# A change to a kernel

A Trainium2 kernel in Tile for eight cores. Each change is traced through the code before it is run; then its result is given, and at the end why.

## The inputs

From the reference program:

~~~python
D_MODEL = 1024
BATCH = 1
SEQ = 256
DEPTH = 2
GRID_W = 64
CTX_LEN = 256
N_MOD = 9
D_FF = 2816
NA_HEADS = 8
NA_HEAD_DIM = 64
NA_WIDTH = NA_HEADS * NA_HEAD_DIM
NA_KH = 8
NA_KW = 16
POOL_WINDOWS = (2, 4, 8, 16)
POOL_GROUPS = len(POOL_WINDOWS)
POOL_WIDTH = D_MODEL - NA_WIDTH
POOL_GROUP_DIM = POOL_WIDTH // POOL_GROUPS
EVEN_IN_WIDTH = 3 * NA_WIDTH + POOL_WIDTH
EVEN_MIX_WIDTH = NA_WIDTH + POOL_WIDTH
CONV_WIDTH = D_MODEL
CONV_K = 3
N_EVEN = (DEPTH + 1) // 2
N_ODD = DEPTH // 2
RMS_EPS = 1e-6
NEG_INF = -1e30
kernel_name = "hybrid_natten_pool_shortconv_dit"
_drawn_inputs = setup_float32
def setup_float32(seed: int = 0) -> dict:
    key = jax.random.key(0)
    ks = jax.random.split(key, 18)
    D = D_MODEL
    def nrm(k, shape, s):
        return jax.random.normal(k, shape, jnp.float32) * s
    return {
        "x": nrm(ks[0], (BATCH, SEQ, D), 1.0),
        "c": nrm(ks[1], (BATCH, D), 1.0),
        "ctx": nrm(ks[2], (BATCH, CTX_LEN, D), 1.0),
        "c_ctx": nrm(ks[3], (D,), 1.0),
        "mod_w": nrm(ks[4], (DEPTH, D, N_MOD * D), 0.5 * D ** -0.5),
        "mod_b": nrm(ks[5], (DEPTH, N_MOD * D), 0.01),
        "norm_g": 1.0 + nrm(ks[6], (DEPTH, 3, D), 0.02),
        "ffn_w13": nrm(ks[7], (DEPTH, 2, D, 2 * D_FF), D ** -0.5),
        "ffn_w2": nrm(ks[8], (DEPTH, 2, D_FF, D), D_FF ** -0.5),
        "even_w_in": nrm(ks[9], (N_EVEN, D, EVEN_IN_WIDTH), D ** -0.5),
        "even_w_out": nrm(ks[10], (N_EVEN, EVEN_MIX_WIDTH, D), EVEN_MIX_WIDTH ** -0.5),
        "na_rpb": nrm(ks[11], (N_EVEN, NA_HEADS, 2 * NA_KH - 1, 2 * NA_KW - 1), 0.1),
        "pool_w": nrm(ks[12], (N_EVEN, POOL_GROUPS, POOL_GROUP_DIM, POOL_GROUP_DIM), POOL_GROUP_DIM ** -0.5),
        "pool_scale": 1.0 + nrm(ks[13], (N_EVEN, POOL_WIDTH), 0.1),
        "conv_w_in": nrm(ks[14], (N_ODD, D, 3 * CONV_WIDTH), D ** -0.5),
        "conv_w": nrm(ks[15], (N_ODD, CONV_K, CONV_WIDTH), CONV_K ** -0.5),
        "conv_w_out": nrm(ks[16], (N_ODD, CONV_WIDTH, D), CONV_WIDTH ** -0.5),
        "final_g": 1.0 + nrm(ks[17], (D,), 0.02),
    }
def setup_float32(seed=0):
    import zlib
    import numpy as np
    out = dict(_drawn_inputs(seed))
    spreads = {}
    factors = {'mod_b': 3.06, 'norm_g': 3.816, 'na_rpb': 8.0, 'final_g': 2.892}
    for name, (base, spread) in spreads.items():
        noise = np.random.default_rng([zlib.crc32(name.encode()), seed]).standard_normal(out[name].shape)
        drawn = base * np.exp(spread * noise) if base else spread * noise
        out[name] = jnp.asarray(drawn.astype(out[name].dtype))
    for name, factor in factors.items():
        out[name] = (out[name] * factor).astype(out[name].dtype)
    return out
def setup_inputs():
    return {k: jnp.asarray(v).astype(jnp.bfloat16) for k, v in setup_float32(0).items()}
~~~

## The kernel

This version passes the check below. Parts that the changes do not touch are left out, as marked.

~~~python
import numpy as np
import ml_dtypes
from concourse import bass, mybir
BF = mybir.dt.bfloat16
F32 = mybir.dt.float32
FP = mybir.dt.float16
I32 = mybir.dt.int32
ACT = mybir.ActivationFunctionType
ALU = mybir.AluOpType
AX = mybir.AxisListType
ALL = ("core_a", "core_b", "hbm")
EPS = 1e-6
NEG = -1e30
HID = 352
RA, RB, RC = -3.334410949664985, 4.997395048512424, 0.37551865
MW = [128, 128, 96]
def input_shard_spec():
    return {
        "ffn_w2": (None, None, ALL, None),
        "na_rpb": (None, ALL, None, None),
        "pool_w": (None, ("core_a", "core_b"), "hbm", None),
        "pool_scale": (None, ("core_a", "core_b")),
        "conv_w": (None, None, ALL),
        "conv_w_out": (None, ALL, None),
    }
# ... lines 26 to 52 left out
def kernel(tc, ins, outs):
    nc = tc.nc
    out = outs[0]
    V, S, G, T, Q = nc.vector, nc.scalar, nc.gpsimd, nc.tensor, nc.sync
# ... lines 57 to 59 left out
    scr = nc.dram_tensor("rpb_scratch", [7, 128], BF)
# ... lines 61 to 66 left out
    ):
        rcv = [cm.tile([128, 1024], BF, name=f"rcv{i}") for i in range(8)]
        hnb = [cm.tile([128, 8, 8, 16], FP, name=f"hn{i}") for i in range(10)]
        mdr = [cm.tile([128, 24, 2], F32, name=f"mdr{i}") for i in range(6)]
        fin = [cm.tile([128, 1024], BF, name=f"fin{i}") for i in range(2)]
# ... lines 72 to 75 left out
        with tc.manual_schedule(engines=engines), tc.collective(replica_groups=groups, shared_outs=shared, sems=56) as cc:
            nsem = [0]
            def bcast(dst, src, **kw):
                sem = cc.sems[nsem[0]]
                nsem[0] += 1
                inc = cc.remote_dma_broadcast_einops(dst, src, remote_sem=sem, **kw)
                cc.wait_inc(sem, inc, acquire=[dst])
            def psum(tag, shape, dt=F32):
                return pp.tile(shape, dt, name="ps_" + tag, tag=tag)
            scrg = nc.dram_tensor("gate_scratch", [6, 1024], FP)
            rowsB = wk.tile([120, 128], BF, name="rowsB", bufs=1)
            G.dma_start(out=rowsB[0:72, :], in_=ins["mod_b"][0].rearrange("(k p) -> k p", p=128))
            G.dma_start(out=rowsB[72:120, :], in_=ins["norm_g"].rearrange("l g (k p) -> (l g k) p", p=128))
            rrow = wk.tile([7, 128], BF, name="rrow", bufs=1)
# ... lines 90 to 92 left out
            base = cm.tile([128, 656], BF, name="base")
            rowsA = wk.tile([16, 128], BF, name="rowsA", bufs=1)
# ... lines 95 to 98 left out
            mw00 = mwp.tile([128, 8, 384], BF, name="mw", tag="mw")
# ... lines 100 to 103 left out
            xin = wk.tile([64, 1024], BF, name="xin", bufs=1)
# ... lines 105 to 111 left out
            def load_mw(l, g):
                t = mwp.tile([128, 8, 384], BF, name="mw", tag="mw")
                v = ins["mod_w"][l].rearrange("(k p) n -> p k n", p=128)
                mwt[l, g] = t
                return [Q.dma_start(out=t[:], in_=v[:, :, bass.ds(pid * 384 + 3072 * g, 384)])]
            def after(inst, *loads):
                for load in loads:
                    for d in load():
                        tc.add_manual_dep(
                            d.ins, inst.ins.name,
                            mybir.DependencyInfo(mybir.DependencyClass.Sync, mybir.DependencyReason.DATA),
                            reason="load window")
            w13t, w2t = {}, {}
            def load_ffn(l, i):
                t = wp.tile([128, 8, 2 * HID], BF, name=f"w13_{l}{i}")
                v = ins["ffn_w13"][l, i].rearrange("(k p) n -> p k n", p=128)
                u = wp.tile([128, 3, 1024], BF, name=f"w2_{l}{i}")
                w = ins["ffn_w2"][l, i]
                w13t[l, i], w2t[l, i] = t, u
                return (
                    lambda: [Q.dma_start(out=t[:, :, 0:HID], in_=v[:, :, bass.ds(pid * HID, HID)])],
                    lambda: [Q.dma_start(out=t[:, :, HID:2 * HID], in_=v[:, :, bass.ds(pid * HID + 2816, HID)])],
                    lambda: [Q.dma_start(out=u[:, 0:2, :], in_=w[0:256].rearrange("(j p) n -> p j n", p=128)),
                             Q.dma_start(out=u[0:96, 2, :], in_=w[256:352])],
                    lambda: [Q.dma_start(out=u[:, 0:2, :], in_=w[0:256].rearrange("(j p) n -> p j n", p=128))],
                    lambda: [Q.dma_start(out=u[0:96, 2, :], in_=w[256:352])],
                )
            ldf = {(l, i): load_ffn(l, i) for l in range(2) for i in range(2)}
            ev = ins["even_w_in"][0].rearrange("(k p) n -> p k n", p=128)
            wkq = wp.tile([128, 8, 128], BF, name="wkq")
            wvu = wp.tile([128, 8, 128], BF, name="wvu")
            wcomb = wp.tile([128, 1024], BF, name="wcomb")
            wop = wp.tile([128, 1024], BF, name="wop")
            pq = Q.snap(pid // 2)
            pmat = wp.tile([128, 2, 256], BF, name="pmat")
            pw = wp.tile([64, 128], BF, name="pw")
            def load_kq():
                return [Q.dma_start(out=wkq[:, :, 0:64], in_=ev[:, :, bass.ds(pid * 64 + 512, 64)]),
                        Q.dma_start(out=wkq[:, :, 64:128], in_=ev[:, :, bass.ds(pid * 64, 64)])]
            def load_vu():
                return [Q.dma_start(out=wvu[:, :, 0:64], in_=ev[:, :, bass.ds(pid * 64 + 1024, 64)]),
                        Q.dma_start(out=wvu[:, :, 64:128], in_=ev[:, :, bass.ds(pid * 64 + 1536, 64)])]
            def load_eout():
                return [
                    Q.dma_start(out=pw[:], in_=ins["pool_w"][0, 0]),
                    Q.dma_start(out=wop[:], in_=ins["even_w_out"][0, bass.ds(pq * 128 + 512, 128), :]),
                    Q.dma_start(out=wcomb[0:64, :], in_=ins["even_w_out"][0, bass.ds(pid * 64, 64), :]),
                    Q.dma_start(out=pmat[:],
                                in_=pool_c[bass.ds(pq, 1), :, :].rearrange("o (j p) n -> p (o j) n", p=128)),
                ]
            wcv = wp.tile([128, 8, 3, 128], BF, name="wcv")
            cv = ins["conv_w_in"][0].rearrange("(k p) n -> p k n", p=128)
            wco = wp.tile([128, 1024], BF, name="wco")
            def load_cv(j):
                return lambda: [Q.dma_start(out=wcv[:, :, j, :], in_=cv[:, :, bass.ds(pid * 128 + 1024 * j, 128)])]
            def load_wco():
                return [Q.dma_start(out=wco[:], in_=ins["conv_w_out"][0])]
            ones = cm.tile([128, 128], BF, name="ones")
            V.memset(ones[:], 1.0 / 1024.0)
            one1 = cm.tile([128, 64], BF, name="one1")
            V.memset(one1[:], 1.0)
            identf = cm.tile([128, 128], F32, name="identf")
            V.tensor_copy(identf[:], ident)
            identh = cm.tile([128, 128], FP, name="identh")
            V.tensor_copy(identh[:], ident)
            pA = psum("m", [128, 16], BF)
            T.transpose(pA[:], rowsA[:], ident[0:16, 0:16])
            scf = cm.tile([128, 8, 2], F32, name="scf")
            S.activation(scf[:].rearrange("p k s -> p s k"), pA[:].rearrange("p (s k) -> p s k", s=2), ACT.Silu)
            S.preload_act_table(ACT.Sqrt)
            sc = cm.tile([128, 8, 2, 2], BF, name="sc")
            V.tensor_copy(sc[:, :, 0, :], scf[:])
            V.tensor_tensor(sc[:, :, 1, :], scf[:], sc[:, :, 0, :], ALU.subtract)
            md = {}
            def warm(n, tag="ab2"):
                w = psum(tag, [128, 512])
                for _ in range(n):
                    T.matmul(w[:], lhsT=ident, rhs=base[:, 0:512], start=True, stop=True)
            def mods(l, g):
                t = mwt[l, g]
                pm = psum("m", [128, 3, 2, 2])
                for j in range(3):
                    for k in range(8):
                        T.matmul(pm[:, j], lhsT=t[:, k, j * 128:(j + 1) * 128], rhs=sc[:, k],
                                 start=k == 0, stop=k == 7)
                pay = wk.tile([128, 3, 2], F32, name="mpay", tag="mpay")
                r = V.tensor_reduce(pay[:], pm[:].rearrange("p j h s -> p j s h"), AX.X, ALU.add)
                i = l * 3 + g
                bcast(mdr[i][:], pay[:], repeat="R p j s -> S p (R j) s")
                return r
            def mods_in(l, g):
                i = l * 3 + g
                m = cm.tile([128, 24, 2], F32, name=f"md{i}")
                bsrc = (colB if l == 0 else colC)[:, 24 * g:24 * g + 24]
                V.tensor_tensor(m[:], mdr[i][:], bsrc.unsqueeze(2).to_broadcast([128, 24, 2]), ALU.add)
                n = 2 if (l == 0 and g < 2) else 1
                gs = cm.tile([128, 2, 8], F32, name=f"gs{i}")
                for s in range(n):
                    V.scalar_tensor_tensor(gs[:, s, :], m[:, 8:16, s], 1.0, gcol(l, g), ALU.add, ALU.mult)
                gt = cm.tile([128, 8], FP, name=f"gt{i}")
                V.tensor_scalar(gt[:], m[:, 16:24, 0], 1.0 if g == 1 else 0.5, None, ALU.mult)
                md[l, g] = (gs, m, gt)
            grows, w2g = {}, {}
            def gate_t(l, g, tag):
                i = l * 3 + g
                pT = psum(tag, [8, 128], FP)
                T.transpose(pT[:], md[l, g][2][:], identh[:])
                t = wk.tile([8, 128], FP, name="gT", tag="gT")
                V.tensor_copy(t[:], pT[:])
                Q.dma_start(out=scrg[i].rearrange("(k p) -> k p", p=128), in_=t[:])
            def gate_load(l, g):
                grows[l, g] = wk.tile([128, 1024], FP, name="grow", tag="grow")
                return [Q.dma_start(out=grows[l, g][:], in_=bass.AP(scrg, (l * 3 + g) * 1024, [[0, 128], [1, 1024]]))]
            def fold_w2(l, i, js=range(3)):
                u = w2t[((0, 0), (0, 1), (0, 0))[2 * l + i - 1]][:].bitcast(FP)
                w2g[l, i] = u
                for j in js:
                    V.tensor_tensor(u[0:MW[j], j, :], w2t[l, i][0:MW[j], j, :], grows[l, 2 * i][0:MW[j], :], ALU.mult)
            def bk(ap):
                return ap.unsqueeze(2).to_broadcast([128, 8, 16])
            def rstd_sqrt(v, n, P=128):
                q = wk.tile([P, n], F32, name="nq", tag=f"nq{n}")
                S.activation(q[:], v, ACT.Sqrt, scale=RC * RC)
                r = wk.tile([P, n], F32, name="nr", tag=f"nr{n}")
                V.reciprocal(r[:], q[:])
                return r
            def rstd(v, n, P=128, mid=None):
                return rstd_b(*rstd_a(v, n, P), n, P, mid)
            def rstd_a(v, n, P=128):
                y = wk.tile([P, n], F32, name="ny", tag=f"ny{n}")
                V.tensor_scalar(y[:].bitcast(I32), v.bitcast(I32), -0.5, 1597463007.0, ALU.mult, ALU.add)
                a = wk.tile([P, n], F32, name="na", tag=f"na{n}")
                V.tensor_tensor(a[:], y[:], y[:], ALU.mult)
                h = wk.tile([P, n], F32, name="nb", tag=f"nb{n}")
                V.tensor_tensor(h[:], a[:], v, ALU.mult)
                return y, h
            def rstd_b(y, h, n, P=128, mid=None):
                q = wk.tile([P, n], F32, name="nq", tag=f"nq{n}")
                V.scalar_tensor_tensor(q[:], h[:], RA, h[:], ALU.add, ALU.mult)
                if mid:
                    mid()
                r = wk.tile([P, n], F32, name="nr", tag=f"nr{n}")
                V.scalar_tensor_tensor(r[:], q[:], RB, y[:], ALU.add, ALU.mult)
                return r
            nh = [0]
            nr = [0]
            def next_rcv():
                i = nr[0] % 8
                nr[0] += 1
                return rcv[i]
            def a2a(rc, ysb, lo=0, hi=1024):
                bcast(rc[:, lo:hi], ysb[:, lo:hi], rearrange="R (S t) d -> S (R t) d")
            class Chain:
                def __init__(self, rc, x_old, gate, name, tag):
                    self.rc, self.x_old, self.gate, self.name, self.tag = rc, x_old, gate, name, tag
                def res(self, norm=True):
                    if self.gate is not None:
                        self.res_a()
                        self.res_b()
                        return
                    self.keep = norm
                    self.ps = psum(self.tag, [128, 8, 16])
                    T.matmul(self.ps[:].rearrange("p k t -> p (k t)"), lhsT=identf[:],
                             rhs=self.x_old.rearrange("p k t -> p (k t)"), start=True, stop=False)
                    if norm:
                        st = psum("w", [128, 16])
                        self.st = st[:]
                        T.matmul(self.st, lhsT=epsm, rhs=one1[:, 0:16], start=True, stop=False)
                    for k in range(8):
                        T.matmul(self.ps[:, k, :], lhsT=self.rc[:, k * 128:(k + 1) * 128], rhs=sel, start=False, stop=k == 7)
                    self.sq = wk.tile([128, 8, 16], BF, name="sq", tag="sq")
                    S.activation(self.sq[:], self.ps[:], ACT.Square)
                def res_a(self, norm=True):
                    ss = psum(self.tag, [128, 256])
                    ps, self.st = ss[:, 0:128].rearrange("p (k t) -> p k t", k=8), ss[:, 128:144]
                    for k in range(8):
                        T.matmul(ps[:, k, :], lhsT=self.rc[:, k * 128:(k + 1) * 128], rhs=sel, start=True, stop=True)
                    if norm:
                        T.matmul(self.st, lhsT=epsm, rhs=one1[:, 0:16], start=True, stop=False)
                    self.t1 = wk.tile([128, 8, 16], F32, name="t1", tag="t1")
                    V.tensor_tensor(self.t1[:], ps, bk(self.gate), ALU.mult)
                def res_b(self):
                    xn = cm.tile([128, 8, 16], F32, name=self.name)
                    V.tensor_tensor(xn[:], self.t1[:], self.x_old, ALU.add)
                    sq = wk.tile([128, 8, 16], BF, name="sq", tag="sq")
                    S.activation(sq[:], xn[:], ACT.Square)
                    self.x, self.sq = xn, sq
                def scale(self, gcols):
                    self.xg = wk.tile([128, 8, 16], F32, name="xg", tag="xg")
                    if self.gate is not None:
                        V.tensor_tensor(self.xg[:], self.x[:], bk(gcols), ALU.mult)
                        return
                    V.tensor_tensor(self.xg[:], self.ps[:], bk(gcols), ALU.mult)
                    self.x = cm.tile([128, 8, 16], F32, name=self.name)
                    V.tensor_copy(self.x[:], self.ps[:])
                def stat(self):
                    for k in range(8):
                        T.matmul(self.st, lhsT=ones[:], rhs=self.sq[:, k, :], start=False, stop=k == 7)
                def norm_a(self):
                    self.yh = rstd_a(self.st, 16)
                def norm_b(self, shift):
                    return self.modulate(rstd_b(*self.yh, 16), shift)
                def norm(self, shift, root=False):
                    self.stat()
                    return self.modulate((rstd_sqrt if root else rstd)(self.st, 16), shift)
                def modulate(self, r, shift):
                    xr = wk.tile([128, 8, 16], F32, name="xr", tag="xr")
                    V.tensor_tensor(xr[:], self.xg[:], r[:].unsqueeze(1).to_broadcast([128, 8, 16]), ALU.mult)
                    self.z = wk.tile([128, 8, 16], FP, name="z", tag="z", bufs=4)
                    return V.tensor_tensor(self.z[:], xr[:], bk(shift), ALU.add)
                def send(self):
                    return send_hn(self.z[:])
            def send_hn(z):
                i = nh[0] % 10
                nh[0] += 1
                bcast(hnb[i][:], z, repeat="R p k t -> S p R k t")
                return hnb[i]
            def evict_y(y0, y1):
                ysb = wk.tile([128, 1024], BF, name="ysb", tag="ysb", bufs=3)
                rc = next_rcv()
                S.copy(ysb[:, 0:512], y0[:])
                a2a(rc, ysb, 0, 512)
                e = V.tensor_copy(ysb[:, 512:1024], y1[:])
                a2a(rc, ysb, 512, 1024)
                return e, rc
            def ffn(hn, l, i, fill, split=True):
                w13, w2 = w13t[l, i], w2g.get((l, i), w2t[l, i])
                def at(n):
                    for f in fill.get(n, ()):
                        f()
                hs = []
                rc = next_rcv()
                for m in range(3):
                    mp = MW[m]
                    ps = psum(f"ab{m}", [128, 2, 128])
                    for ab in range(2):
                        for k in range(8):
                            T.matmul(ps[0:mp, ab, :], lhsT=w13[:, k, ab * HID + m * 128:ab * HID + m * 128 + mp],
                                     rhs=hn[:, :, k, :], start=k == 0, stop=k == 7)
                        if ab == 0:
                            at(2 * m)
                    at(("p", m))
                    sa = wk.tile([128, 128], F32, name="sa", tag=f"sa{m}")
                    si = S.activation(sa[0:mp, :], ps[0:mp, 0, :], ACT.Silu)
                    if m == 0 and "early" in fill:
                        after(si, *fill["early"])
                    h = wk.tile([128, 128], BF, name="h", tag=f"h{m}")
                    V.tensor_tensor(h[0:mp, :], sa[0:mp, :], ps[0:mp, 1, :], ALU.mult)
                    hs.append(h)
                    at(2 * m + 1)
                ysb = wk.tile([128, 1024], BF, name="ysb", tag="ysb", bufs=3)
                for n in range(2):
                    y = psum(f"y{n}", [128, 512])
                    for m in range(3):
                        mp = MW[m]
                        T.matmul(y[:], lhsT=hs[m][0:mp, :], rhs=w2[0:mp, m, n * 512:(n + 1) * 512],
                                 start=m == 0, stop=m == 2)
                        at(6 + 3 * n + m)
                    e = S.copy(ysb[:, n * 512:(n + 1) * 512], y[:])
                    if split:
                        a2a(rc, ysb, n * 512, (n + 1) * 512)
                if "evict" in fill:
                    after(e, *fill["evict"])
                if not split:
                    a2a(rc, ysb)
                return rc
            pX = [psum(t, [128, 8, 32], BF) for t in ("y1", "y0")]
            for h in (1, 0):
                for k in range(8):
                    T.transpose(pX[h][:, k, :], xin[32 * h:32 * h + 32, k * 128:(k + 1) * 128],
                                ident[32 * h:32 * h + 32, 32 * h:32 * h + 32])
            def mod_block(pm, j):
                for k in range(8):
                    i = T.matmul(pm, lhsT=mw00[:, k, j * 128:(j + 1) * 128], rhs=sc[:, k], start=k == 0, stop=k == 7)
                return i
# ... lines 387 to 389 left out
            pay = wk.tile([128, 3, 2], F32, name="mpay", tag="mpay")
            V.tensor_reduce(pay[:, 0:2], pm[:, 0:2].rearrange("p j h s -> p j s h"), AX.X, ALU.add)
            bcast(mdr[0][:, 0:16], pay[:, 0:2], repeat="R p j s -> S p (R j) s")
            sq4 = wk.tile([128, 4, 8, 16], BF, name="sq4", bufs=1)
            xr4 = cm.tile([128, 4, 8, 16], F32, name="xr4")
# ... lines 395 to 408 left out
            colB = cm.tile([128, 120], F32, name="colB")
            V.tensor_copy(colB[:, 0:72], pB[:, 0:72])
            V.tensor_scalar(colB[:, 72:120], pB[:, 72:120], RC, None, ALU.mult)
            xn4 = wk.tile([128, 4, 8, 16], F32, name="xn4", bufs=1)
            def norm4(c2):
                V.tensor_tensor(xn4[:, 2 * c2:2 * c2 + 2], xr4[:, 2 * c2:2 * c2 + 2],
                                r4[c2][:].rearrange("p (c t) -> p c t", c=2).unsqueeze(2)
                                .to_broadcast([128, 2, 8, 16]), ALU.mult)
            warm(8, "ab1")
            hn0 = [None] * 4
            m = cm.tile([128, 24, 2], F32, name="md0")
            V.tensor_tensor(m[:, 0:16], mdr[0][:, 0:16], colB[:, 0:16].unsqueeze(2).to_broadcast([128, 16, 2]), ALU.add)
            gs = cm.tile([128, 2, 8], F32, name="gs0")
# ... lines 422 to 427 left out
            rowsC = wk.tile([84, 128], BF, name="rowsC", bufs=1)
# ... lines 429 to 432 left out
            for c4 in (2, 3, 0, 1):
                s = c4 // 2
                xg = wk.tile([128, 8, 16], F32, name="xg", tag="xg")
                V.tensor_tensor(xg[:], xn4[:, c4], bk(gs[:, s, :]), ALU.mult)
                z = wk.tile([128, 8, 16], FP, name="z", tag="z", bufs=4)
                zi = V.tensor_tensor(z[:], xg[:], bk(m[:, 0:8, s]), ALU.add)
                if c4 == 2:
                    after(zi, ldf[0, 0][2], lambda: [
                        Q.dma_start(out=mw00[:, :, 256:384], in_=mv[:, :, bass.ds(pid * 128 + 2048, 128)])])
                if c4 == 3:
                    norm4(0)
                hn0[c4] = send_hn(z[:])
            gt = cm.tile([128, 2, 8], F32, name="gt0")
            md[0, 0] = (gs, m, gt)
            def gate_pay():
                mod_block(pm[:, 2], 2)
                V.tensor_reduce(pay[:, 2:3], pm[:, 2:3].rearrange("p j h s -> p j s h"), AX.X, ALU.add)
                bcast(mdr[0][:, 16:24], pay[:, 2:3], repeat="R p j s -> S p (R j) s")
            def gate0():
                V.tensor_tensor(m[:, 16:24], mdr[0][:, 16:24],
                                colB[:, 16:24].unsqueeze(2).to_broadcast([128, 8, 2]), ALU.add)
                V.tensor_scalar(gt[:].rearrange("p s k -> p k s"), m[:, 16:24], 0.5, None, ALU.mult)
            xres = [xr4[:, c4] for c4 in range(4)]
            braw = wk.tile([128, 2, 4, 64], BF, name="braw", bufs=1)
            def load_braw():
                return [Q.dma_start(out=braw[64 * r2:64 * r2 + 64, i],
                                    in_=bass.AP(scr, (2 - 2 * i + r2) * 128, [[1, 64], [128, 4], [1, 64]]))
                        for i in range(2) for r2 in range(2)]
            colC = cm.tile([128, 84], F32, name="colC")
            fg = colC[:, 76:84]
            bias = cm.tile([128, 2, 256], BF, name="bias")
            def small_in():
                pC = psum("w", [128, 84], BF)
                T.transpose(pC[:], rowsC[:], ident[0:84, 0:84])
                V.tensor_copy(colC[:, 0:76], pC[:, 0:76])
                V.tensor_scalar(colC[:, 76:84], pC[:, 76:84], RC, None, ALU.mult)
            def bias_in():
                for i in range(2):
                    V.tensor_tensor(bias[:, i, :], braw[:, i].rearrange("p a b -> p (a b)"), maskc, ALU.add)
            ch = [None] * 4
            hn1 = [None] * 4
            def R(c):
                return lambda: ch[c].res()
            def X(c, lg):
                return lambda: ch[c].scale(md[lg][0][:, c // 2, :])
            def N(c, lg, *loads, root=False):
                return lambda: after(ch[c].norm(md[lg][1][:, 0:8, c // 2], root), *loads)
            def start_chain(c, rc, lg, tag):
                gate = md[lg][2][:, c // 2, :] if lg == (0, 0) else None
                ch[c] = Chain(rc, xres[c], gate, f"{tag}_{c}", "sm"[c % 2])
            fw = {}
            def fold0():
                pP = psum("w", [128, 64], BF)
                T.transpose(pP[:], pw[:], ident[0:64, 0:64])
                fw["t"] = wk.tile([128, 64], BF, name="pwT", bufs=1)
                V.tensor_scalar(fw["t"][:], pP[:], colC[:, 75:76], None, ALU.mult)
            def fold1(n):
                def f():
                    pW = psum("w", [128, 512])
                    T.matmul(pW[64:128, :], lhsT=fw["t"][:], rhs=wop[:, n * 512:(n + 1) * 512], start=True, stop=True)
                    S.copy(wcomb[64:128, n * 512:(n + 1) * 512], pW[64:128, :])
                return f
            lm = lambda l, g: (lambda: load_mw(l, g))
            L1 = (0, 1)
            def S3():
                hn1[3] = ch[3].send()
            rc = ffn(hn0[2], 0, 0, {"evict": [lm(0, 1), load_kq, load_vu], 8: [small_in]}, False)
            start_chain(2, rc, (0, 0), "x1")
            rc = ffn(hn0[3], 0, 0, {1: [gate_pay], 5: [gate0, R(2)], "evict": [load_eout, load_braw]}, False)
            start_chain(3, rc, (0, 0), "x1")
            mods(0, 1)
            rc = ffn(hn0[0], 0, 0, {5: [R(3), lambda: mods_in(0, 1), X(2, L1)], 6: [N(2, L1)],
                                    "evict": [lm(0, 2), ldf[0, 1][0]]}, False)
            start_chain(0, rc, (0, 0), "x1")
            hn1[2] = ch[2].send()
            rc = ffn(hn0[1], 0, 0, {0: [X(3, L1), N(3, L1)], 1: [S3, fold0, lambda: gate_t(0, 1, "w"), lambda: gate_load(0, 1)], 4: [R(0)],
                                    5: [X(0, L1), fold1(0)], 8: [fold1(1)], 7: [N(0, L1)], 10: [bias_in],
                                    "evict": [ldf[0, 1][1], ldf[0, 1][3]]})
            start_chain(1, rc, (0, 0), "x1")
            hn1[0] = ch[0].send()
            kc = cm.tile([64, 4, 128], FP, name="kc")
            vc = cm.tile([128, 4, 64], FP, name="vc")
            qc = cm.tile([64, 2, 128], FP, name="qc")
            uc = cm.tile([128, 2, 64], FP, name="uc")
            order4 = (2, 3, 0, 1)
            def proj_k(c, tag):
                ps = psum(tag, [64, 128])
                for k in range(8):
                    T.matmul(ps[:], lhsT=wkq[:, k, 0:64], rhs=hn1[c][:, :, k, :], start=k == 0, stop=k == 7)
                S.copy(kc[:, c, :], ps[:])
            def proj_q(c, tag):
                ps = psum(tag, [64, 128])
                for k in range(8):
                    T.matmul(ps[:], lhsT=wkq[:, k, 64:128], rhs=hn1[c][:, :, k, :], start=k == 0, stop=k == 7)
                S.mul(qc[:, c, :], ps[:], 0.125)
            vut = {}
            def proj_vu(c, tag, out=True):
                ps = psum(tag, [128, 128])
                n = 128 if c < 2 else 64
                for k in range(8):
                    T.matmul(ps[0:n, :], lhsT=wvu[:, k, 0:n], rhs=hn1[c][:, :, k, :], start=k == 0, stop=k == 7)
                vut[c] = wk.tile([128, 128], FP, name="vut", tag="vut")
                if out:
                    V.tensor_copy(vut[c][0:n], ps[0:n])
                return ps
            def trans_vu(c, tag):
                n = 128 if c < 2 else 64
                pv = psum(tag, [128, 128], FP)
                T.transpose(pv[:, 0:n], vut[c][0:n], identh[0:n, 0:n])
                if c < 2:
                    V.tensor_copy(uc[:, c, :], pv[:, 64:128])
                V.tensor_copy(vc[:, c, :], pv[:, 0:64])
            proj_k(2, "ab0")
            S.preload_act_table(ACT.Sqrt)
            proj_vu(2, "ab1")
            proj_k(3, "ab2")
            proj_vu(3, "m")
            R(1)()
            X(1, L1)()
            trans_vu(2, "w")
            sps = [psum(f"y{i}", [128, 512]) for i in range(2)]
            N(1, L1, ldf[0, 1][4], lm(1, 0), ldf[1, 0][0], root=True)()
            S.preload_act_table(ACT.Exp)
            hn1[1] = ch[1].send()
            trans_vu(3, "w")
            proj_q(0, "ab1")
            proj_k(0, "ab0")
            proj_vu(0, "ab2")
            wcombg = wp.tile([128, 1024], FP, name="wcombg")
            V.tensor_tensor(wcombg[:], wcomb[:], grows[0, 1][:], ALU.mult)
            after(mods(0, 2), ldf[1, 0][1])
            T.matmul(sps[0][:, 256:512], lhsT=qc[:, 0, :], rhs=kc[:, 2:4].rearrange("p c t -> p (c t)"),
                     start=True, stop=True)
            T.matmul(sps[0][:, 0:128], lhsT=anti, rhs=bias[:, 0, 0:128], start=True, stop=False)
            T.matmul(sps[0][:, 0:128], lhsT=qc[:, 0, :], rhs=kc[:, 0, :], start=False, stop=True)
            trans_vu(0, "w")
            nms = wk.tile([128, 3], F32, name="nms", bufs=1)
            V.reduce_max(nms[:, 0:1], sps[0][:, 256:512], AX.X, negate=True)
            V.reduce_max(nms[:, 1:2], sps[0][:, 0:128], AX.X, negate=True)
            proj_k(1, "ab0")
            proj_q(1, "ab1")
            T.matmul(sps[0][:, 128:256], lhsT=anti, rhs=bias[:, 0, 128:256], start=True, stop=False)
            T.matmul(sps[0][:, 128:256], lhsT=qc[:, 0, :], rhs=kc[:, 1, :], start=False, stop=True)
            T.matmul(sps[1][:, 0:256], lhsT=anti, rhs=bias[:, 1, :], start=True, stop=False)
            T.matmul(sps[1][:, 0:256], lhsT=qc[:, 1, :], rhs=kc[:, 0:2].rearrange("p c t -> p (c t)"),
                     start=False, stop=True)
            T.matmul(sps[1][:, 256:512], lhsT=qc[:, 1, :], rhs=kc[:, 2:4].rearrange("p c t -> p (c t)"),
                     start=True, stop=True)
            mix = cm.tile([128, 256], BF, name="mix")
            pes, dgs, pts = [], [], []
            for i in range(2):
                nm = wk.tile([128, 1], F32, name="nm", tag="nm")
                if i == 0:
                    V.reduce_max(nms[:, 2:3], sps[0][:, 128:256], AX.X, negate=True)
                    V.tensor_reduce(nm[:], nms[:], AX.X, ALU.min)
                else:
                    V.reduce_max(nm[:], sps[i][:], AX.X, negate=True)
                pe = wk.tile([128, 512], FP, name="pe", tag="pe")
                sm = wk.tile([128, 1], F32, name="sm", tag="sm")
                S.activation(pe[:], sps[i][:], ACT.Exp, bias=nm[:], scale=1.0, accum_out=sm[:])
                pes.append((pe, sm))
            pvu1 = proj_vu(1, "ab2", False)
            V.tensor_copy(vut[1][:], pvu1[:])
            trans = psum("w", [128, 128], FP)
            T.transpose(trans[:], vut[1][:], identh[:])
            def recip(i):
                rs = wk.tile([128, 1], F32, name="rs", tag="rs")
                V.reciprocal(rs[:], pes[i][1][:])
                dg = wk.tile([128, 128], FP, name="dg", tag="dg")
                V.tensor_scalar(dg[:], ident, rs[:], None, ALU.mult)
                dgs.append(dg)
            def probs(i):
                pt = [psum(t, [128, 2, 128]) for t in (("m", "ab0"), ("ab2", "ab1"))[i]]
                for j in range(4):
                    T.matmul(pt[j // 2][:, j % 2, :], lhsT=pes[i][0][:, j * 128:(j + 1) * 128], rhs=dgs[i][:],
                             start=True, stop=True)
                p = wk.tile([128, 4, 128], FP, name="pts", tag="pts")
                S.copy(p[:, 2:4], pt[1][:])
                pts.append(p)
                return lambda: V.tensor_copy(p[:, 0:2], pt[0][:])
            def attend(i):
                po = psum(("y0", "s")[i], [128, 128])
                for j in (2, 3, 0, 1):
                    T.matmul(po[0:64, :], lhsT=vc[:, j, :], rhs=pts[i][:, j, :], start=j == 2, stop=j == 1)
                V.tensor_copy(mix[0:64, i * 128:(i + 1) * 128], po[0:64, :])
            recip(0)
            V.tensor_copy(uc[:, 1, :], trans[:, 64:128])
            V.tensor_copy(vc[:, 1, :], trans[:, 0:64])
            recip(1)
            ev0 = probs(0)
            ev0()
            pd = psum("y1", [128, 256])
            for j in range(2):
                T.matmul(pd[64:128, :], lhsT=uc[:, j, :], rhs=pmat[:, j, :], start=j == 0, stop=j == 1)
            S.copy(mix[64:128, :], pd[64:128, :])
            ev1 = probs(1)
            attend(0)
            ev1()
            mods_in(0, 2)
            for i in range(2):
                ys = []
                if i == 1:
                    attend(1)
                for n in range(2):
                    y = psum(("m", "ab0", "y0", "y1")[2 * i + n], [128, 512])
                    T.matmul(y[:], lhsT=mix[:, i * 128:(i + 1) * 128], rhs=wcombg[:, n * 512:(n + 1) * 512],
                             start=True, stop=True)
                    ys.append(y)
                xres[i] = ch[i].x[:]
                e, rc = evict_y(*ys)
                start_chain(i, rc, L1, "x2")
                if i == 0:
                    S.preload_act_table(ACT.Sqrt)
            gate_t(0, 2, "ab1")
            L = (0, 2)
            hn = [None, None]
            late = {}
            def N1(lg, *loads, root=False):
                def f():
                    N(1, lg, *loads, root=root)()
                    hn[1] = ch[1].send()
                late["f"] = f
            R(0)()
            X(0, L)()
            mods(1, 0)
            N(0, L, lambda: gate_load(0, 2), ldf[1, 0][2], root=True)()
            hn[0] = ch[0].send()
            R(1)()
            X(1, L)()
            warm(2)
            N1(L, lm(1, 1), root=True)
            late["f"]()
            S.preload_act_table(ACT.Silu)
            warm(6)
            fold_w2(0, 1)
            def S0():
                hn[0] = ch[0].send()
            def ffn_stage(l, i, lg, nx, fa, last, ea, eb):
                rc = ffn(hn[0], l, i, {**fa, 5: [lambda: mods_in(*nx)], 7: [lambda: gate_t(*nx, "m"), lambda: gate_load(*nx)],
                                       "evict": ea})
                for c in range(2):
                    xres[c] = ch[c].x[:]
                start_chain(0, rc, lg, f"x{l}{i}")
                rc = ffn(hn[1], l, i, {2: [R(0), X(0, nx)], 4: [lambda: ch[0].stat()],
                                       ("p", 2): [lambda: ch[0].norm_a()],
                                       5: [lambda: ch[0].norm_b(md[nx][1][:, 0:8, 0])], 6: [] if last else [S0], "evict": eb})
                if last:
                    S0()
                start_chain(1, rc, lg, f"x{l}{i}")
            ffn_stage(0, 1, (0, 2), (1, 0), {}, False,
                      [load_cv(1), load_cv(2)], [load_cv(0), ldf[1, 1][0]])
            fold_w2(1, 0)
            mods(1, 1)
            warm(3)
            N1((1, 0), load_wco)
            ffn_stage(1, 0, (1, 0), (1, 1), {0: [R(1), X(1, (1, 0))], 2: [late["f"]]}, True,
                      [lm(1, 2), ldf[1, 1][1]], [ldf[1, 1][2]])
            S.preload_act_table(ACT.Sqrt)
            wcog = wp.tile([128, 1024], FP, name="wcog")
            V.tensor_tensor(wcog[:], wco[:], grows[1, 1][:], ALU.mult)
            warm(3)
            mods(1, 2)
            warm(2)
            R(1)()
            X(1, (1, 1))()
            N1((1, 1), root=True)
            for c in range(2):
                xres[c] = ch[c].x[:]
            zp = cm.tile([128, 258], F32, name="zp")
            V.memset(zp[:, 0:1], 0.0)
            V.memset(zp[:, 257:258], 0.0)
            pj = [psum(f"ab{j}", [128, 2, 128]) for j in range(3)]
            cgs = cm.tile([128, 2, 128], F32, name="cgs")
            tap = lambda j: colC[:, 72 + j:73 + j]
            cb = [cm.tile([128, 128], F32, name=f"cb{c}") for c in range(2)]
            def conv_in(c, js):
                for j in js:
                    for k in range(8):
                        T.matmul(pj[j][:, c, :], lhsT=wcv[:, k, j, :], rhs=hn[c][:, :, k, :],
                                 start=k == 0, stop=k == 7)
            def conv_z(c):
                S.copy(cgs[:, c], pj[1][:, c])
                V.tensor_tensor(zp[:, 1 + 128 * c:129 + 128 * c], cgs[:, c], pj[2][:, c], ALU.mult)
            def conv_ab(c):
                a = wk.tile([128, 128], F32, name="ca", tag="ca")
                S.mul(a[:], zp[:, 128 * c:128 * c + 128], tap(0))
                V.scalar_tensor_tensor(cb[c][:], zp[:, 128 * c + 1:128 * c + 129], tap(1), a[:], ALU.mult, ALU.add)
            def conv_de(c, lo, hi):
                V.scalar_tensor_tensor(cd[c][:, lo:hi], zp[:, 128 * c + 2 + lo:128 * c + 2 + hi], tap(2), cb[c][:, lo:hi],
                                       ALU.mult, ALU.add)
                V.tensor_tensor(ce[c][:, lo:hi], cd[c][:, lo:hi], pj[0][:, c, lo:hi], ALU.mult)
            def conv_out(c):
                ys = []
                for n in range(2):
                    y = psum(f"y{n}", [128, 512])
                    T.matmul(y[:], lhsT=ce[c][:], rhs=wcog[:, n * 512:(n + 1) * 512], start=True, stop=True)
                    ys.append(y)
                return ys
# ... lines 731 to 734 left out
            cd = [cm.tile([128, 128], F32, name=f"cd{c}") for c in range(2)]
            ce = [cm.tile([128, 128], BF, name=f"ce{c}") for c in range(2)]
            conv_de(0, 0, 127)
            mods_in(1, 2)
            warm(2, "y1")
            gate_t(1, 2, "s")
            gate_load(1, 2)
            warm(1, "y1")
            pe1 = psum("m", [128, 2, 16])
            for j in (1, 2):
                for k in range(8):
                    T.matmul(pe1[:, j - 1, :], lhsT=wcv[:, k, j, :], rhs=hn[1][:, 0, k, :],
                             start=k == 0, stop=k == 7)
            ec = wk.tile([128, 1], F32, name="ec", bufs=1)
            V.tensor_scalar(ec[:], pe1[:, 0, 0:1], tap(2), None, ALU.mult)
            V.scalar_tensor_tensor(cd[0][:, 127:128], pe1[:, 1, 0:1], ec[:], cb[0][:, 127:128], ALU.mult, ALU.add)
            V.tensor_tensor(ce[0][:, 127:128], cd[0][:, 127:128], pj[0][:, 0, 127:128], ALU.mult)
            conv_in(1, (1,))
            e, rc = evict_y(*conv_out(0))
            conv_in(1, (2,))
            conv_z(1)
            conv_in(1, (0,))
            start_chain(0, rc, (1, 1), "x5")
            conv_ab(1)
            warm(3, "m")
            L = (1, 2)
            R(0)()
            X(0, L)()
            conv_de(1, 0, 128)
            ys = conv_out(1)
            N(0, L, root=True)()
            hn[0] = ch[0].send()
            ysb = wk.tile([128, 1024], BF, name="ysb", tag="ysb", bufs=3)
            rc = next_rcv()
            for n in range(2):
                S.copy(ysb[:, 512 * n:512 * n + 512], ys[n][:])
                a2a(rc, ysb, 512 * n, 512 * n + 512)
            S.preload_act_table(ACT.Silu)
            start_chain(1, rc, (1, 1), "x5")
            fold_w2(1, 1)
            warm(7)
            N1(L)
            for c in range(2):
                xres[c] = ch[c].x[:] if c == 0 else None
            def final(c):
                xb = wk.tile([128, 8, 16], BF, name="xb", tag="xb")
                V.tensor_tensor(xb[:], ch[c].ps[:], bk(fg), ALU.mult)
                st = psum("w", [16, 1])
                T.matmul(st[:], lhsT=epsm[:, 0:16], rhs=one1[:, 0:1], start=True, stop=False)
                for k in range(8):
                    T.matmul(st[:], lhsT=ch[c].sq[:, k, :], rhs=ones[:, 0:1], start=False, stop=k == 7)
                pf = [psum(t, [16, 4, 128], BF) for t in ("ab1", "ab0")]
                for k in range(8):
                    T.transpose(pf[k // 4][:, k % 4, :], xb[:, k, :], ident)
                r = (rstd_sqrt if c else rstd)(st[:], 1, 16)
                pay = wk.tile([16, 1024], BF, name="fpay", tag="fpay")
                S.mul(pay[:, 0:512], pf[0][:].rearrange("t k p -> t (k p)"), r[:])
                V.tensor_scalar(pay[:, 512:1024], pf[1][:].rearrange("t k p -> t (k p)"), r[:], None, ALU.mult)
                return pay
            def gather(c, pay):
                for lo in ((512, 0) if c else (0,)):
                    hi = lo + (512 if c else 1024)
                    bcast(fin[c][:, lo:hi], pay[:, lo:hi], repeat="R t d -> S (R t) d")
                for lo in ((512, 0) if c else (0,)):
                    hi = lo + (512 if c else 1024)
                    Q.dma_start(out=out[0, 128 * c:128 * c + 128, lo:hi], in_=fin[c][:, lo:hi])
            pays = [None, None]
            def final0():
                pays[0] = final(0)
            rc = ffn(hn[0], 1, 1, {0: [R(1), X(1, L)], 2: [late["f"]]})
            xres[1] = ch[1].x[:]
            start_chain(0, rc, (1, 2), "x6")
            rc = ffn(hn[1], 1, 1, {3: [lambda: ch[0].res(False)]})
            start_chain(1, rc, (1, 2), "x6")
            final0()
            gather(0, pays[0])
            S.preload_act_table(ACT.Sqrt)
            warm(3)
            ch[1].res(False)
            gather(1, final(1))
~~~

## The check

Each version is built for the chip and then run in the instruction-level simulator with its race detector on. The run must end, and the outputs must be finite and agree with the reference within bounds. A version can fail by a data race, a semaphore race, a deadlock, NaN or inf, wrong values, a read of memory that it has not written, or a refusal by the build. The simulator fills memory that was never written with NaN and refuses most reads of bytes that still belong to an earlier tile. Tile gives a tile its slot at its first write; tiles of one tag take their slots in the order in which the code first writes them, while other ready work may be reordered; a deadlock over slots is found when the kernel is built.

## Change 1, to the kernel above

~~~diff
--- before.py
+++ after.py
@@ -187,9 +187,9 @@
                 w = psum(tag, [128, 512])
                 for _ in range(n):
                     T.matmul(w[:], lhsT=ident, rhs=base[:, 0:512], start=True, stop=True)
-            def mods(l, g):
+            def mods(l, g, tag="m"):
                 t = mwt[l, g]
-                pm = psum("m", [128, 3, 2, 2])
+                pm = psum(tag, [128, 3, 2, 2])
                 for j in range(3):
                     for k in range(8):
                         T.matmul(pm[:, j], lhsT=t[:, k, j * 128:(j + 1) * 128], rhs=sc[:, k],
@@ -217,7 +217,7 @@
                 pT = psum(tag, [8, 128], FP)
                 T.transpose(pT[:], md[l, g][2][:], identh[:])
                 t = wk.tile([8, 128], FP, name="gT", tag="gT")
-                V.tensor_copy(t[:], pT[:])
+                S.copy(t[:], pT[:])
                 Q.dma_start(out=scrg[i].rearrange("(k p) -> k p", p=128), in_=t[:])
             def gate_load(l, g):
                 grows[l, g] = wk.tile([128, 1024], FP, name="grow", tag="grow")
@@ -263,16 +263,15 @@
                 bcast(rc[:, lo:hi], ysb[:, lo:hi], rearrange="R (S t) d -> S (R t) d")
             class Chain:
                 def __init__(self, rc, x_old, gate, name, tag):
+                    self.ps = None
                     self.rc, self.x_old, self.gate, self.name, self.tag = rc, x_old, gate, name, tag
                 def res(self, norm=True):
                     if self.gate is not None:
                         self.res_a()
                         self.res_b()
                         return
-                    self.keep = norm
-                    self.ps = psum(self.tag, [128, 8, 16])
-                    T.matmul(self.ps[:].rearrange("p k t -> p (k t)"), lhsT=identf[:],
-                             rhs=self.x_old.rearrange("p k t -> p (k t)"), start=True, stop=False)
+                    if self.ps is None:
+                        self.pre()
                     if norm:
                         st = psum("w", [128, 16])
                         self.st = st[:]
@@ -281,6 +280,10 @@
                         T.matmul(self.ps[:, k, :], lhsT=self.rc[:, k * 128:(k + 1) * 128], rhs=sel, start=False, stop=k == 7)
                     self.sq = wk.tile([128, 8, 16], BF, name="sq", tag="sq")
                     S.activation(self.sq[:], self.ps[:], ACT.Square)
+                def pre(self):
+                    self.ps = psum(self.tag, [128, 8, 16])
+                    T.matmul(self.ps[:].rearrange("p k t -> p (k t)"), lhsT=identf[:],
+                             rhs=self.x_old.rearrange("p k t -> p (k t)"), start=True, stop=False)
                 def res_a(self, norm=True):
                     ss = psum(self.tag, [128, 256])
                     ps, self.st = ss[:, 0:128].rearrange("p (k t) -> p k t", k=8), ss[:, 128:144]
@@ -502,10 +505,10 @@
             start_chain(3, rc, (0, 0), "x1")
             mods(0, 1)
             rc = ffn(hn0[0], 0, 0, {5: [R(3), lambda: mods_in(0, 1), X(2, L1)], 6: [N(2, L1)],
-                                    "evict": [lm(0, 2), ldf[0, 1][0]]}, False)
+                                    9: [lambda: gate_t(0, 1, "w"), lambda: gate_load(0, 1)], "evict": [lm(0, 2), ldf[0, 1][0]]}, False)
             start_chain(0, rc, (0, 0), "x1")
             hn1[2] = ch[2].send()
-            rc = ffn(hn0[1], 0, 0, {0: [X(3, L1), N(3, L1)], 1: [S3, fold0, lambda: gate_t(0, 1, "w"), lambda: gate_load(0, 1)], 4: [R(0)],
+            rc = ffn(hn0[1], 0, 0, {0: [X(3, L1), N(3, L1)], 1: [S3, fold0], 4: [R(0)],
                                     5: [X(0, L1), fold1(0)], 8: [fold1(1)], 7: [N(0, L1)], 10: [bias_in],
                                     "evict": [ldf[0, 1][1], ldf[0, 1][3]]})
             start_chain(1, rc, (0, 0), "x1")
@@ -611,7 +614,7 @@
                 pts.append(p)
                 return lambda: V.tensor_copy(p[:, 0:2], pt[0][:])
             def attend(i):
-                po = psum(("y0", "s")[i], [128, 128])
+                po = psum(("y0", "w")[i], [128, 128])
                 for j in (2, 3, 0, 1):
                     T.matmul(po[0:64, :], lhsT=vc[:, j, :], rhs=pts[i][:, j, :], start=j == 2, stop=j == 1)
                 V.tensor_copy(mix[0:64, i * 128:(i + 1) * 128], po[0:64, :])
@@ -633,8 +636,9 @@
                 ys = []
                 if i == 1:
                     attend(1)
+                    ch[0].pre()
                 for n in range(2):
-                    y = psum(("m", "ab0", "y0", "y1")[2 * i + n], [128, 512])
+                    y = psum(("ab2", "ab0", "y0", "y1")[2 * i + n], [128, 512])
                     T.matmul(y[:], lhsT=mix[:, i * 128:(i + 1) * 128], rhs=wcombg[:, n * 512:(n + 1) * 512],
                              start=True, stop=True)
                     ys.append(y)
@@ -643,7 +647,6 @@
                 start_chain(i, rc, L1, "x2")
                 if i == 0:
                     S.preload_act_table(ACT.Sqrt)
-            gate_t(0, 2, "ab1")
             L = (0, 2)
             hn = [None, None]
             late = {}
@@ -654,21 +657,23 @@
                 late["f"] = f
             R(0)()
             X(0, L)()
-            mods(1, 0)
+            warm(1)
             N(0, L, lambda: gate_load(0, 2), ldf[1, 0][2], root=True)()
             hn[0] = ch[0].send()
+            gate_t(0, 2, "ab1")
             R(1)()
             X(1, L)()
-            warm(2)
+            mods(1, 0, "ab0")
             N1(L, lm(1, 1), root=True)
             late["f"]()
             S.preload_act_table(ACT.Silu)
-            warm(6)
+            warm(3)
+            mods_in(1, 0)
             fold_w2(0, 1)
             def S0():
                 hn[0] = ch[0].send()
             def ffn_stage(l, i, lg, nx, fa, last, ea, eb):
-                rc = ffn(hn[0], l, i, {**fa, 5: [lambda: mods_in(*nx)], 7: [lambda: gate_t(*nx, "m"), lambda: gate_load(*nx)],
+                rc = ffn(hn[0], l, i, {**fa, 3: [lambda: mods_in(*nx)] if last else [], 7: [lambda: gate_t(*nx, "m"), lambda: gate_load(*nx)],
                                        "evict": ea})
                 for c in range(2):
                     xres[c] = ch[c].x[:]
@@ -690,8 +695,9 @@
             S.preload_act_table(ACT.Sqrt)
             wcog = wp.tile([128, 1024], FP, name="wcog")
             V.tensor_tensor(wcog[:], wco[:], grows[1, 1][:], ALU.mult)
-            warm(3)
-            mods(1, 2)
+            warm(2)
+            ch[1].pre()
+            mods(1, 2, "s")
             warm(2)
             R(1)()
             X(1, (1, 1))()
@@ -756,7 +762,8 @@
             conv_in(1, (0,))
             start_chain(0, rc, (1, 1), "x5")
             conv_ab(1)
-            warm(3, "m")
+            ch[0].pre()
+            warm(2, "m")
             L = (1, 2)
             R(0)()
             X(0, L)()
@@ -809,6 +816,7 @@
             final0()
             gather(0, pays[0])
             S.preload_act_table(ACT.Sqrt)
-            warm(3)
+            ch[1].pre()
+            warm(2)
             ch[1].res(False)
             gather(1, final(1))
~~~

### Trace

1. Hunks in order.
 - `mods` gains `tag="m"`, the PSUM bank for `pm`.
 - `gate_t` evicts `pT` (FP, PSUM) to `gT` with `S.copy` instead of VectorE.
 - `Chain` gets `self.ps = None` and `pre()`. The identity matmul with `start=True` moves there, and `keep` goes.
 - `gate_t(0, 1, "w")` and `gate_load(0, 1)` move from key 1 of the fourth ffn to key 9 of the third.
 - `attend(1)` takes bank "w" instead of "s".
 - `ch[0].pre()` follows `attend(1)`, and the first projected `y` takes "ab2" instead of "m".
 - `gate_t(0, 2, "ab1")` moves from before `R(0)()` to after `hn[0] = ch[0].send()`. `mods(1, 0, "ab0")` moves after `X(1, L)()`, and `mods_in(1, 0)` comes before `fold_w2(0, 1)`.
 - `ffn_stage` does `mods_in` at key 3, only when `last`.
 - `ch[1].pre()` comes before `mods(1, 2, "s")`, `ch[0].pre()` comes before the "m" warm, and a last `ch[1].pre()` precedes the final `res(False)`. Warm counts shrink.

2. `S.copy(t[:], pT[:])`: is it legal? The source is PSUM fp16 [8,128] and the destination is SBUF. The Trainium skill's PSUM page lets ScalarE read any dtype at element alignment. The narrow-write rule concerns PSUM outputs, and this output is SBUF. The ScalarE page says copy is in every set as filler, so no table issue arises. Closed.

3. `pre()` splits an accumulation group. `self.ps` is opened with `start=True` over all 128 columns, and later `res` adds `start=False` matmuls per k. Could another `start=True` land in the same bank between them? Each tag appears to own its bank, so the question is who writes that tag in between.
 - First site: `"sm"[0]` is "s". Between `ch[0].pre()` and `R(0)()` the matmuls go to "y0" and "y1", and `st` goes to "w". No "s" tile lies between. The operand `x_old` is `xres[0]`, set at i == 0 from `ch[0].x[:]`, before `start_chain(0, ...)`. It is written.
 - Second site: `ch[1].pre()` takes "m". `mods(1, 2, "s")` goes to "s" and the warms go to "ab2". No "m" tile comes before `R(1)()`.
 - Third site: `ch[0].pre()` takes "s", whose previous tile is `gate_t(1, 2, "s")`, read by `S.copy` before. The warm uses "m".
 - Last site: "m", with the warm on "ab2".
 `res` finds `self.ps` not None and does not open the group twice. Chains with a gate return early through `res_a`, which uses a local `ps`. Closed.

4. Slots: could a one-bank tag wait for a tile whose reader comes later?
 - `attend(1)` on "w": the previous "w" tile is `trans`, read by the two copies to `uc[:, 1, :]` and `vc[:, 1, :]` before `recip(1)`.
 - `st` in `R(0)` needs "w" again. Its predecessor `po` is read by the copy into `mix[0:64, 128:256]` inside `attend(1)`.
 - `y` on "ab2": the previous tile is `pt[0]` of `probs(1)`, read by `ev1()`, which is issued before the loop. `y` on "ab0" follows `pt[1]` of `probs(0)`, read by `S.copy`.
 - `warm(1)` on "ab2" follows that `y`, evicted by `S.copy`. `mods(1, 0, "ab0")` follows the second `y`, evicted by `V.tensor_copy`.
 - `mods(1, 2, "s")` follows the `x10` chain-0 `ps`, whose readers `Square`, `xg` and the `x` copy all stand in the second ffn of `ffn_stage`.
 No cycle appears.

5. The (0,1) gate move: `mods_in(0, 1)` sits at key 5 of the same ffn and key 9 (n=1, m=0) is later, so `md[0, 1][2]` exists. Inside key 9 `gate_t` stores `scrg[1]` and then `gate_load` reads it. Write precedes read. `grows[0, 1]` is used later by `wcombg`. Closed.

6. The (0,2) gate move: who writes `scrg[2]` before it is read? The index is i = 0*3+2 = 2, elements 2048 to 3071 of `scrg`. The only writer is `gate_t(0, 2, ...)`: `Q.dma_start(out=scrg[i]...)`. The reader is `gate_load(0, 2)` through `bass.AP(scrg, 2048, [[0, 128], [1, 1024]])`.
 The question is when the lambda runs. `N(0, L, lambda: gate_load(0, 2), ldf[1, 0][2], root=True)()` calls `after(ch[0].norm(...), *loads)`. `after` runs `for d in load()` on the spot, so the load DMA is created there. In the new order that is before `hn[0] = ch[0].send()` and before `gate_t(0, 2, "ab1")`.

7. Can anything still put the write first? The dependency added in `after` ties the load only to the norm's last VectorE instruction. Dependencies follow program order: the load now comes first, so it has no producer to wait for, and the later store can only be held back behind it as a write after read. On the Sync queue the load is also issued first. The other `gate_t` calls use i = 1, 3, 4, 5, so no other store covers row 2, and `scrg` is a scratch tensor that no input fills. The load therefore copies 1024 never-written fp16 values to all 128 partitions of `grows[0, 2]`, on every schedule.

8. What uses it: `fold_w2(0, 1)` multiplies `w2t[0, 1]` by `grows[0, 2]` for j = 0, 1, 2. Every element of `w2g[0, 1]` is then built from that unwritten memory, and the two ffn passes of stage (0,1) would carry its NaN fill on. The later `gate_t(0, 2)` fills `scrg[2]`, but no further `gate_load(0, 2)` reads it.

9. Remaining places. `mods_in(1, 0)` follows `mods(1, 0, "ab0")` and its broadcast, and `md[1, 0]` is ready for key 7 of the first stage. For the second stage key 3 runs `mods_in(1, 1)` after `mods(1, 1)`, before key 7, and `fa` there has only keys 0 and 2, so nothing is overwritten. `keep` has no printed reader.

10. Weighing: the split accumulation groups and the bank moves close. The gate load for (0,2) precedes its only store in program order, with certainty. The first fault met is a read of unwritten DRAM scratch; NaN in the folded weights is its consequence and the second candidate label. The forecast is failure by reading memory never written.

Verdict before the run: it reads memory that it has not written, or goes out of bounds (chance of passing: 3 in 100).

### Result

The version produced NaN or inf.

~~~text
concourse.bass_interp.WorkerFailure: Worker process crashed during simulation: 1 (exit code 1), 3 (exit code 1), 4 (exit code 1), 6 (exit code 1), 7 (exit code 1), 8 (exit code 1)
Worker 1 raised bass_rust.NonfiniteError: gate_scratch has 131072 nan elements, 100%
(The other workers' errors are in this exception's `raised`, and on stderr.)
~~~

## Trying a fix

Step 6 found it: the 131072 `nan` elements of `gate_scratch` are 128 x 1024, the read of `gate_load(0, 2)`. A repair must create that load after its store. Placing it behind `gate_t(0, 2, "ab1")` keeps the delayed gate; the other printed pairs are already ordered.

~~~diff
--- before.py
+++ after.py
@@ -659,7 +659,8 @@
             X(0, L)()
             warm(1)
-            N(0, L, lambda: gate_load(0, 2), ldf[1, 0][2], root=True)()
+            N(0, L, ldf[1, 0][2], root=True)()
             hn[0] = ch[0].send()
             gate_t(0, 2, "ab1")
+            gate_load(0, 2)
             R(1)()
             X(1, L)()
~~~

The load now follows the store of row 2 in program order, so it waits for written data, and `fold_w2(0, 1)` still comes later. The load loses its extra tie to the norm, but its buffer and scratch dependencies remain, as at key 7. No tile or semaphore is added. The remaining risk is a second fault in the moved banks or broadcasts, hidden until now; the printed uses show none. Chance of passing: 88 in 100.

The patched version passed the check.

The pass confirms that row 2 is stored before it is loaded and that no second fault that the check can report stood behind it; the patched version was not run on a chip. The patch cures the fault and keeps the delayed `gate_t(0, 2, "ab1")`. It gives up the edge from the norm to this load and the load's place ahead of `ldf[1, 0][2]` on the Sync queue. The printed code shows no other pair to mend.

## Why change 1 failed

The code decides it together with Tile's rule for dependencies: `after` creates its loads at the call, and for its source data a load waits only for stores that precede it in program order. Before the change, `gate_t(0, 2, "ab1")` stood ahead of `R(0)()`, so the store came first.

On a chip the load would also run before the store and `fold_w2(0, 1)` would scale the weights by whatever the scratch held, so it would be harmed; not run.

The trace in hindsight. The forecast of failure and its cause were right, but the label was not: step 10 and the verdict chose a read of memory never written, while the run was recorded as NaN or inf, which step 10 had put second. Steps 6 and 7 decided the cause. The message reports NaN in the scratch buffer itself, not in the folded weights.

Step 8 is false in "Every element of `w2g[0, 1]`": for j = 2 the fold writes rows 0 to 95 only, since `MW[2]` is 96.

The patched version passed with all the other edits in place, which settles in the simulator, for the change as a whole, the doubts on split groups, bank tags and the moved `mods_in`. The trace named no second fault.

To carry over. When a DRAM scratch store is moved later, find every load of the same elements, including loads created inside a lambda passed to a helper that calls it at once, and check that each still follows the store.
